# A change to a kernel

A Trainium2 kernel in Tile. Each change is traced through the code before it is run; then its result is given, and at the end why.

## The inputs

From the reference program:

~~~python
D_MODEL = 1024
BATCH = 1
SEQ = 1024
DEPTH = 1
GRID_W = 64
CTX_LEN = 256
HEAD_DIM = 64
A_HEADS = 8
A_KV_HEADS = 2
A_GROUPS = A_HEADS // A_KV_HEADS
B_HEADS = 8
B_KV_HEADS = 2
B_GROUPS = B_HEADS // B_KV_HEADS
WINDOW = 128
BLOCK = 128
ROPE_THETA = 10000.0
D_FF = 2816
CONV_WIDTH = 3
LN_EPS = 1e-5
QK_EPS = 1e-6
N_MOD = 6
DEEPNORM_ALPHA = (2.0 * DEPTH) ** 0.25
DEEPNORM_BETA = (8.0 * DEPTH) ** -0.25
OFF_QA = 0
OFF_KA = OFF_QA + A_HEADS * HEAD_DIM
OFF_VA = OFF_KA + A_KV_HEADS * HEAD_DIM
OFF_QB = OFF_VA + A_KV_HEADS * HEAD_DIM
OFF_KB = OFF_QB + B_HEADS * HEAD_DIM
OFF_VB = OFF_KB + B_KV_HEADS * HEAD_DIM
OFF_GA = OFF_VB + B_KV_HEADS * HEAD_DIM
OFF_GB = OFF_GA + D_MODEL
IN_COLS = OFF_GB + D_MODEL
kernel_name = "hybrid_window_axial_gqa_convffn_dit_layer"
_drawn_inputs = setup_inputs
def setup_inputs(seed: int = 0) -> dict:
    key = jax.random.key(seed)
    ks = jax.random.split(key, 24)
    f32 = jnp.float32
    def normal(k, shape, scale):
        return jax.random.normal(k, shape, f32) * scale
    L = DEPTH
    return {
        "x": normal(ks[0], (BATCH, SEQ, D_MODEL), 1.0),
        "c": normal(ks[1], (BATCH, D_MODEL), 1.0),
        "ctx": normal(ks[2], (BATCH, CTX_LEN, D_MODEL), 1.0),
        "c_ctx": normal(ks[3], (D_MODEL,), 1.0),
        "w_mod": normal(ks[4], (L, D_MODEL, N_MOD * D_MODEL), 0.5 * D_MODEL ** -0.5),
        "b_mod": normal(ks[5], (L, N_MOD * D_MODEL), 0.02),
        "w_in": normal(ks[6], (L, D_MODEL, IN_COLS), D_MODEL ** -0.5),
        "b_in": normal(ks[7], (L, IN_COLS), 0.02),
        "attn_sink": normal(ks[8], (L, A_HEADS), 0.5),
        "q_norm_g": 1.0 + normal(ks[9], (L, HEAD_DIM), 0.05),
        "k_norm_g": 1.0 + normal(ks[10], (L, HEAD_DIM), 0.05),
        "w_branch_a": normal(ks[11], (L, A_HEADS * HEAD_DIM, D_MODEL), (A_HEADS * HEAD_DIM) ** -0.5),
        "w_branch_b": normal(ks[12], (L, B_HEADS * HEAD_DIM, D_MODEL), (B_HEADS * HEAD_DIM) ** -0.5),
        "w_out": normal(ks[13], (L, D_MODEL, D_MODEL), DEEPNORM_BETA * D_MODEL ** -0.5),
        "ln1_g": 1.0 + normal(ks[14], (L, D_MODEL), 0.05),
        "ln1_b": normal(ks[15], (L, D_MODEL), 0.02),
        "w_up": normal(ks[16], (L, D_MODEL, 2 * D_FF), D_MODEL ** -0.5),
        "conv_w": normal(ks[17], (L, CONV_WIDTH, 2 * D_FF), CONV_WIDTH ** -0.5),
        "conv_b": normal(ks[18], (L, 2 * D_FF), 0.02),
        "w_down": normal(ks[19], (L, D_FF, D_MODEL), DEEPNORM_BETA * D_FF ** -0.5),
        "ln2_g": 1.0 + normal(ks[20], (L, D_MODEL), 0.05),
        "ln2_b": normal(ks[21], (L, D_MODEL), 0.02),
    }
def setup_inputs(seed=0):
    import zlib
    import numpy as np
    out = dict(_drawn_inputs(seed))
    spreads = {}
    factors = {'ctx': 8.0,
     'c_ctx': 4.175,
     'b_mod': 6.204,
     'b_in': 8.0,
     'attn_sink': 8.0,
     'q_norm_g': 8.0,
     'k_norm_g': 8.0,
     'w_branch_a': 3.036,
     'ln1_b': 2.857,
     'conv_b': 8.0,
     'ln2_b': 2.756}
    for name, (base, spread) in spreads.items():
        noise = np.random.default_rng([zlib.crc32(name.encode()), seed]).standard_normal(out[name].shape)
        drawn = base * np.exp(spread * noise) if base else spread * noise
        out[name] = jnp.asarray(drawn.astype(out[name].dtype))
    for name, factor in factors.items():
        out[name] = (out[name] * factor).astype(out[name].dtype)
    return out
~~~

## The kernel

This version passes the check below. Parts that the changes do not touch are left out, as marked.

~~~python
from contextlib import ExitStack
import concourse.bass as bass
import concourse.tile as tile
from concourse import mybir
from concourse._compat import with_exitstack
F32 = mybir.dt.float32
R32 = mybir.dt.float32r
AF = mybir.ActivationFunctionType
ALU = mybir.AluOpType
AX = mybir.AxisListType
P = 128
D = 1024
T = 1024
NC = 256
KT = 8
NT = 8
HD = 64
NK = T + NC
FF = 2816
NF = FF // P
GRID = 64
LN_EPS = 1e-5
QK_EPS = 1e-6
ALPHA = 2.0 ** 0.25
HALF = 512
POOL_LO = 3
LAG = 2
SPAN = 0.8
VOFF = 0.0
UHE = lambda nc, gv: nc.vector if gv else nc.gpsimd
WDL = lambda nc: nc.vector
GL = lambda nc: nc.gpsimd
VSPAN = 1.0
VSC = 0, 2
@with_exitstack
def layer_kernel(
    ctx: ExitStack,
    tc: tile.TileContext,
    xT, ctxT, c_row, cc_row, wmodT, bmod, w_kv, w_qa, w_qb, w_g, b_kv, b_qa, b_qb, b_g,
    sink, qg, kg, w_a, w_b, w_out, ln1, ln2, w_up, conv, convb, w_dn,
    rope_c, rope_s, ident_in, mask_in, out,
):
    nc = tc.nc
    PSUM = bass.MemoryType.PSUM
    def split(src, hi, lo, hi_eng, lo_eng):
        if hi_eng is nc.scalar:
            nc.scalar.copy(hi, src)
        elif hi_eng is nc.gpsimd:
            nc.gpsimd.tensor_scalar(out=hi, in0=src, scalar1=1.0, scalar2=0.0, op0=ALU.mult, op1=ALU.add)
        else:
            hi_eng.tensor_copy(hi, src)
        lo_eng.tensor_tensor(out=lo, in0=src, in1=hi.bitcast(F32), op=ALU.subtract)
    def mm3(ps, a, b, start, stop):
        nc.tensor.matmul(ps, a[0], b[0], start=start, stop=False)
        nc.tensor.matmul(ps, a[0], b[1], start=False, stop=False)
        nc.tensor.matmul(ps, a[1], b[0], start=False, stop=stop)
    const = ctx.enter_context(tc.tile_pool(name="const", bufs=1, side="left"))
    def ctile(shape, dt, name):
        return const.tile(shape, dt, tag=name, name=name)
# ... lines 60 to 62 left out
    modc = ctile([P, 48], F32, "modc")
# ... lines 64 to 71 left out
    lnx = ctile([P, 32], F32, "lnx")
    cvw = ctile([P, 2 * NF, 3], F32, "cvw")
    cvb = ctile([P, 2 * NF], F32, "cvb")
    onec = ctile([P, 1], F32, "onec")
    onesf = ctile([P, P], F32, "onesf")
    mhalf = ctile([P, 8], F32, "mhalf")
# ... lines 78 to 80 left out
    hp = tc.alloc_tile_pool(name="hp", bufs=1, side="left", reuse_waits="tile")
    def ht(name, shape=(P, T), dt=F32):
        return hp.tile(list(shape), dt, tag="H", name=name, bufs=19)
    ph1 = tc.alloc_tile_pool(name="ph1", bufs=1, side="right", reuse_waits="tile")
    ps1 = tc.alloc_tile_pool(name="ps1", bufs=8, space=PSUM, reuse_waits="tile")
    def acc_tile(name, dt=F32):
        return ps1.tile([P, 512], dt, tag="acc", name=name)
    ropec = ph1.tile([P, NT, HD], F32, tag="ropec", name="ropec")
    ropes = ph1.tile([P, NT, HD], F32, tag="ropes", name="ropes")
    gcol = ph1.tile([P, 2, HD], F32, tag="gcol", name="gcol")
    def pw(name, shape=(P, 512), dt=F32):
        return ph1.tile(list(shape), dt, tag="pw", name=name, bufs=6)
    def raw(name):
        return ph1.tile([P, 512], F32, tag="raw", name=name, bufs=3)
    def wsplit(wr, nm):
        wh = ph1.tile([P, 512], R32, tag="wp", name=f"wh{nm}", bufs=8)
        wl = ph1.tile([P, 512], R32, tag="wp", name=f"wl{nm}", bufs=8)
        split(wr, wh, wl, nc.scalar, nc.vector)
        return wh, wl
    def bias_tile(src, nm):
        b = ph1.tile([P, 512], F32, tag="bias", name=nm, bufs=2)
        nc.sync.dma_start(b, src.partition_broadcast(P))
        return b
    hTp = tc.alloc_tile_pool(name="hTp", bufs=1, side="right", reuse_waits="tile")
# ... lines 105 to 111 left out
    Q = {}
    acc = [acc_tile(f"q1acc{t}") for t in range(NT)]
    for k in range(KT):
# ... lines 115 to 126 left out
        for j in (0, 1):
            col = j * 8 + k
            junk = ph1.tile([P, D], mybir.dt.bfloat16, tag="junk", name=f"junk{j}_{k}")
# ... lines 130 to 133 left out
        nc.scalar.activation(x, x, AF.Identity, bias=modc[:, k:k + 1], scale=modc[:, 8 + k:9 + k])
        hh = hTp.tile([P, T], R32, tag="hT", name=f"hh{k}", bufs=16)
        hl = hTp.tile([P, T], R32, tag="hT", name=f"hl{k}", bufs=16)
# ... lines 137 to 162 left out
    def bc(ap, H):
        return ap.unsqueeze(1).to_broadcast([P, H, HD])
    def rope(eng, dst, src, H, cs, sn, nm, t1=None, t2=None):
        if t1 is None:
            t1, t2 = pw(f"rt1{nm}"), pw(f"rt2{nm}")
        eng.tensor_tensor(out=t1.rearrange("p (h d) -> p h d", d=HD), in0=src.rearrange("p (h d) -> p h d", d=HD),
                          in1=bc(cs, H), op=ALU.mult)
        sv = src.rearrange("p (h r a f) -> p h r a f", r=2, a=2, f=16)
        tv = t2.rearrange("p (h r a f) -> p h r a f", r=2, a=2, f=16)
        sg = sn.rearrange("p (r a f) -> p r a f", r=2, a=2)
        for a in (0, 1):
            eng.tensor_tensor(out=tv[:, :, :, a, :], in0=sv[:, :, :, 1 - a, :],
                              in1=sg[:, :, a, :].unsqueeze(1).to_broadcast([P, H, 2, 16]), op=ALU.mult)
        eng.tensor_tensor(out=dst, in0=t1, in1=t2, op=ALU.add)
    def gfold(dst, gi, t, eng):
        eng.tensor_tensor(out=dst[:, 0], in0=ropec[:, t], in1=gcol[:, gi], op=ALU.mult)
        sv = ropes[:, t].rearrange("p (r a f) -> p r a f", r=2, a=2)
        gv = gcol[:, gi].rearrange("p (r a f) -> p r a f", r=2, a=2)
        dv = dst[:, 1].rearrange("p (r a f) -> p r a f", r=2, a=2)
        for a in (0, 1):
            eng.tensor_tensor(out=dv[:, :, a, :], in0=sv[:, :, a, :], in1=gv[:, :, 1 - a, :], op=ALU.mult)
    def rms(x3, H, nm, sq=None):
        if sq is None:
            sq = pw(f"sq{nm}")
        nc.scalar.activation(sq.rearrange("p (h d) -> p h d", d=HD), x3, AF.Square)
        ss = ph1.tile([P, 8], F32, tag="ss", name=f"ss{nm}", bufs=2)[:, 0:H]
        nc.vector.tensor_reduce(out=ss, in_=sq.rearrange("p (h d) -> p h d", d=HD), axis=AX.X, op=ALU.add)
        nc.vector.tensor_scalar(out=ss, in0=ss, scalar1=1.0 / HD, scalar2=QK_EPS, op0=ALU.mult, op1=ALU.add)
        nc.gpsimd.tensor_tensor(out=ss, in0=ss, in1=mhalf[:, 0:H], op=ALU.pow)
        nc.vector.tensor_tensor(out=x3, in0=x3, in1=ss.unsqueeze(2).to_broadcast([P, H, HD]), op=ALU.mult)
    def q_evac(br, acc, bias):
        for t in range(NT):
            if t % 2 == 0:
                qq = ht(f"Q{br}_{t}", (P, 2, 512))
            q = qq[:, t % 2]
            if br == 0:
                nc.vector.scalar_tensor_tensor(out=q, in0=acc[t], scalar=0.125, in1=bias, op0=ALU.mult, op1=ALU.add)
            else:
                nc.vector.tensor_tensor(out=q, in0=acc[t], in1=bias, op=ALU.add)
            Q[br, t] = q
    def qpost(br, t):
        q = Q[br, t]
        if br == 0:
            cs, sn = ropec[:, t], ropes[:, t]
        else:
            tb = ph1.tile([P, 2, HD], F32, tag="tb", name=f"tbq{t}", bufs=2)
            gfold(tb, 0, t, nc.gpsimd)
            rms(q.rearrange("p (h d) -> p h d", d=HD), 8, f"q{t}")
            cs, sn = tb[:, 0], tb[:, 1]
        rope(nc.gpsimd if t % 3 == 2 else nc.vector, q, q, 8, cs, sn, f"q{br}_{t}")
# ... lines 213 to 225 left out
    KL = [ht(f"KL{h}", dt=R32) for h in range(4)]
    KC = ht("KC", (P, 4, NC), R32)
    VT = [ht(f"VT{t}", (P, 2, 4, P), R32) for t in range(5)]
    bias_kv = bias_tile(b_kv, "bias_kv")
    def kv_post(t, kv):
# ... lines 231 to 238 left out
        if t < NT:
            tb = ph1.tile([P, 2, HD], F32, tag="tb", name=f"tbk{t}", bufs=2)
# ... lines 241 to 256 left out
    def kv_group(tiles, nm, side):
        acc = {t: acc_tile(f"kvacc{t}") for t in tiles}
        for k in range(KT):
# ... lines 260 to 262 left out
            if NT in tiles:
                cx = ph1.tile([P, NC], F32, tag="cx", name=f"cx{k}", bufs=2)
                nc.sync.dma_start(cx, ctxT[k])
                nc.scalar.activation(cx, cx, AF.Identity, bias=modx[:, k:k + 1], scale=modx[:, 8 + k:9 + k])
                ch = ph1.tile([P, NC], R32, tag="ch", name=f"ch{k}", bufs=4)
                cl = ph1.tile([P, NC], R32, tag="ch", name=f"cl{k}", bufs=4)
# ... lines 269 to 280 left out
        for t in tiles:
            kv = ph1.tile([P, 512], F32, tag="kv", name=f"kv{t}", bufs=6)
# ... lines 283 to 292 left out
    opool = tc.alloc_tile_pool(name="opool", bufs=1, side="right", reuse_waits="tile")
    O = {}
    def otile(br, hf, hl, g):
        key = br, hf, hl, g
        if key not in O:
            O[key] = opool.tile([P, 2, HALF], R32, tag="O", name="O%d%d%d%d" % key, bufs=12)
        return O[key]
    att = tc.alloc_tile_pool(name="att", bufs=1, side="right", reuse_waits="tile")
    ps2 = tc.alloc_tile_pool(name="ps2", bufs=1, space=PSUM, reuse_waits="tile")
    npt = [0]
    maskr = att.tile([P, 2, P], R32, tag="mask", name="maskr")
    mtmp = att.tile([P, 2, P], F32, tag="ot", name="mtmp")
    nc.sync.dma_start(mtmp.rearrange("p a b -> p (a b)"), mask_in)
    nc.vector.tensor_copy(maskr, mtmp)
    def pt_tile(name, dt=F32):
        return ps2.tile([P, 512], dt, tag="pt", name=name, bufs=4)
    def s_tile(name):
        return ps2.tile([P, 512], F32, tag="s", name=name, bufs=3)
    def p_tile(name):
        return att.tile([P, 512], F32, tag="p", name=name, bufs=17)
    def small(name, shape):
        return att.tile(list(shape), F32, tag=name.split("_")[0], name=name,
                        bufs=3 if name[:2] in ("nm", "sm") else 2)
    class Unit:
        def __init__(self, br, i, g):
            self.br, self.i, self.g = br, i, g
            self.nm = f"{br}_{i}_{g}"
            if br == 1:
                self.chunks = [(0, 512), (512, 512)]
                self.kt = list(range(10))
            else:
                w = [j for j in (i - 1, i, i + 1) if 0 <= j < NT]
                self.chunks = [(w[0] * P, len(w) * P)]
                self.kt = w + [8, 9]
            self.nc_ = len(self.chunks) + 1
            self.pc = {}
        def qprep(self):
            nm = self.nm
            q3 = Q[self.br, self.i][:, self.g * 256:(self.g + 1) * 256].rearrange("p (h d) -> p h d", d=HD)
            qs = att.tile([P, 4, P], R32, tag="qs", name=f"qs{nm}", bufs=1)
            split(q3, qs[:, :, 0:HD], qs[:, :, HD:P], nc.gpsimd, nc.gpsimd)
            tr = pt_tile(f"qtr{nm}", R32)
            for h in range(4):
                nc.tensor.transpose(tr[:, h * P:(h + 1) * P], qs[:, h], identr)
            q1 = att.tile([P, 512], R32, tag="q1", name=f"q1{nm}", bufs=2)
            q2 = att.tile([P, 512], R32, tag="q2", name=f"q2{nm}", bufs=2)
            nc.scalar.copy(q1, tr)
            nc.vector.tensor_copy(q2[0:HD], q1[HD:P])
            nc.vector.tensor_copy(q2[HD:P], q1[0:HD])
            self.q = q1, q2
        def qk(self, o, h, ks, stop=True):
            hs = slice(h * P, (h + 1) * P)
            nc.tensor.matmul(o, self.q[0][:, hs], ks, start=True, stop=False)
            nc.tensor.matmul(o, self.q[1][:, hs], ks, start=False, stop=stop)
        def begin(self):
            self.nmx = small(f"nmx_{self.nm}", (P, 4, 3))
            self.sm = small(f"sm_{self.nm}", (P, 4, 3))
        def soft(self, s, p, h, c, W):
            nc.scalar.activation(p, s, AF.Exp, bias=self.nmx[:, h, c:c + 1], accum_out=self.sm[:, h, c:c + 1])
        def lat(self, h, c):
            k0, w = self.chunks[c]
# ... lines 354 to 370 left out
        def cxp(self, pr):
            kh = self.br * 2 + self.g
            c = self.nc_ - 1
            s = s_tile(f"s{self.nm}_x{pr}")
            for a in range(2):
                self.qk(s[:, a * NC:(a + 1) * NC], pr * 2 + a, KC[:, kh])
            nc.vector.reduce_max(self.nmx[:, pr * 2:pr * 2 + 2, c], s.rearrange("p (a b) -> p a b", a=2), axis=AX.X,
                                 negate=True)
            p = p_tile(f"p{self.nm}_x{pr}")
            for a in range(2):
                self.soft(s[:, a * NC:(a + 1) * NC], p[:, a * NC:(a + 1) * NC], pr * 2 + a, c, NC)
                self.pc[pr * 2 + a, c] = p[:, a * NC:(a + 1) * NC]
        def norm(self):
            C = self.nc_
# ... lines 385 to 409 left out
        def score_steps(self):
            steps = [self.begin]
            for pr in range(2):
                for h in (pr * 2, pr * 2 + 1):
                    for c in range(self.nc_ - 1):
                        steps.append(lambda h=h, c=c: self.lat(h, c))
                steps.append(lambda pr=pr: self.cxp(pr))
            steps.append(self.norm)
            return steps
        def pslice(self, h, n):
            if n >= len(self.kt) - 2:
                m = n - len(self.kt) + 2
                return self.pc[h, self.nc_ - 1][:, m * P:(m + 1) * P]
            return self.pc[h, n // 4][:, (n % 4) * P:(n % 4 + 1) * P]
        def value_steps(self):
# ... lines 425 to 428 left out
            def tr_step(n):
# ... lines 430 to 432 left out
                hi = att.tile([P, 512], R32, tag="pth", name=f"pth{nm}_{n}", bufs=4)
                lo = att.tile([P, 512], R32, tag="ptl", name=f"ptl{nm}_{n}", bufs=4)
                npt[0] += 1
                if self.br and npt[0] % POOL_LO == 0:
                    rw = att.tile([P, 512], F32, tag="ptr", name=f"prw{nm}_{n}", bufs=2)
# ... lines 438 to 443 left out
            def av_step(n):
                if n == 0:
                    self.av = ps2.tile([P, 512], F32, tag="av", name=f"av{nm}")
                hi, lo = parts.pop(n)
                v = VT[kt[n] // 2][:, kt[n] % 2, vh]
                nc.tensor.matmul(self.av, v, hi, start=n == 0, stop=False)
                nc.tensor.matmul(self.av, v, lo, start=False, stop=n == last)
            def out_step():
                av = self.av
                up = att.tile([HD, 512], F32, tag="up", name=f"up{nm}", bufs=1)
                nc.scalar.copy(up, av[HD:P])
                ot = att.tile([P, 2, P], F32, tag="ot", name=f"ot{nm}", bufs=1)
                for h in range(2):
                    nc.vector.tensor_tensor(out=ot[h * HD:(h + 1) * HD],
                                            in0=av[0:HD].rearrange("p (a b q) -> p a b q", b=2, q=P)[:, :, h],
                                            in1=up.rearrange("p (a b q) -> p a b q", b=2, q=P)[:, :, h], op=ALU.add)
                hf = self.i // 4
                qs = slice((self.i % 4) * P, (self.i % 4 + 1) * P)
                split(ot, otile(self.br, hf, 0, self.g)[:, :, qs], otile(self.br, hf, 1, self.g)[:, :, qs],
                      nc.gpsimd, nc.gpsimd)
            steps = []
            for n in range(last + 1 + LAG):
                def f(n=n):
                    if n <= last:
                        tr_step(n)
                    if n >= LAG:
                        av_step(n - LAG)
                    if n == last + LAG:
                        out_step()
                steps.append(f)
            return steps
    bT = {}
    def branch_steps(br, wsrc, halves, wpool):
        steps = []
        w = {}
        def ld(f2, key):
            r = wpool.tile([P, 8, P], F32, tag="wraw", name=f"rwb{br}_{key}", bufs=1)
            nc.sync.dma_start(r, wsrc[f2])
            h = wpool.tile([P, 8, P], R32, tag="whl", name=f"hwb{br}_{key}", bufs=2)
            l = wpool.tile([P, 8, P], R32, tag="whl", name=f"lwb{br}_{key}", bufs=2)
            split(r, h, l, nc.gpsimd, nc.gpsimd)
            w[f2] = h, l
        def grp(f, hf, mk):
            if (br, f) not in bT:
                bT[br, f] = ht(f"bT{br}_{f}")
            wh, wl = w[f // 2]
            ps = mk(f"b{br}_{f}_{hf}")
            for j in range(4):
                k = (f % 2) * 4 + j
                a = O[br, hf, 0, j // 2][:, j % 2], O[br, hf, 1, j // 2][:, j % 2]
                mm3(ps, (wh[:, k], wl[:, k]), a, j == 0, j == 3)
            nc.scalar.copy(bT[br, f][:, hf * HALF:(hf + 1) * HALF], ps)
        for f2 in range(4):
            steps.append(lambda f2=f2: ld(f2, f"{f2}_{halves[0]}"))
            for f in (2 * f2, 2 * f2 + 1):
                for hf in halves:
                    steps.append(lambda f=f, hf=hf: grp(f, hf, pt_tile))
        return steps
    units = [Unit(br, i, g) for br in (0, 1) for i in range(NT) for g in range(2)]
    units[0].qprep()
    units[1].qprep()
    fill = []
    nu = len(units)
    vq = []
    for u in range(nu + 1):
        vs = []
        while vq and (vq[0] <= u - 2 or vq[0] >= 16 or u >= 17):
            vs += units[vq.pop(0)].value_steps()
        ss = []
        if u < nu:
            ss = units[u].score_steps()
            if u + 2 < nu:
                ss.append(units[u + 2].qprep)
        if u == 18:
            fill += branch_steps(0, w_a, (0, 1), att)
        if u == 26:
            fill += branch_steps(1, w_b, (0,), att)
        nf = 0
        if u >= 18:
            left = (26 if u < 26 else 33) - u
            nf = -(-len(fill) // left)
        fs = [fill.pop(0) for _ in range(nf)]
        tot = max(len(vs), len(ss), 1)
        seq = []
        for lst, of, sp in ((ss, 0.0, SPAN), (vs, VOFF, VSPAN), (fs, 0.0, 1.0)):
            for n, st_ in enumerate(lst):
                seq.append((of + sp * (n + 0.5) / len(lst), st_))
        for _, st_ in sorted(seq, key=lambda e: e[0]):
            st_()
        if u < nu:
            vq.append(u)
    for st_ in branch_steps(1, w_b, (1,), att):
        st_()
    ps2.release()
    att.release()
    post = tc.alloc_tile_pool(name="post", bufs=1, side="left", reuse_waits="tile")
    ps3 = tc.alloc_tile_pool(name="ps3", bufs=1, space=PSUM, reuse_waits="tile")
    opool.release()
    za = tc.alloc_tile_pool(name="za", bufs=1, side="right", reuse_waits="tile")
    def ta(name, dt=F32):
        return za.tile([P, T], dt, tag="A", name=name, bufs=8)
    def tz(name, dt=F32):
        return za.tile([P, T], dt, tag="Z", name=name, bufs=8)
    def tm(name, dt=F32, w=T):
        return post.tile([P, w], dt, tag="m", name=name, bufs=4)
    def big(name):
        return ps3.tile([P, T], F32, tag="big", name=name, bufs=3)
    def sml(name, w=512):
        return ps3.tile([P, w], F32, tag="sml", name=name, bufs=2)
    def weight(src, nm, n, tag="w", he=None, le=None, bufs=4, rtag="raw", rbufs=2):
        r = post.tile([P, n, P], F32, tag=rtag, name=f"r{nm}", bufs=rbufs)
        nc.sync.dma_start(r, src)
        h = post.tile([P, n, P], R32, tag=tag, name=f"h{nm}", bufs=bufs)
        l = post.tile([P, n, P], R32, tag=tag, name=f"l{nm}", bufs=bufs)
        split(r, h, l, he or nc.gpsimd, le or nc.gpsimd)
        return h, l
    def hsl(hf):
        return slice(hf * HALF, (hf + 1) * HALF)
    def gemm(ps, w, a, n, halves=(0, 1), hook=None):
        for k in range(n):
            for hf in halves:
                s = hsl(hf)
                mm3(ps[:, s], (w[0][:, k], w[1][:, k]), (a[k][0][:, s], a[k][1][:, s]), k == 0, k == n - 1)
                if hook:
                    hook()
    hg = []
    for k in range(KT):
        x = tm(f"xg{k}")
        nc.sync.dma_start(x, xT[k])
        nc.scalar.activation(x, x, AF.Identity, bias=modc[:, k:k + 1], scale=modc[:, 8 + k:9 + k])
        mk = tz if k < 4 else ta
        h, l = mk(f"gh{k}", R32), mk(f"gl{k}", R32)
        split(x, h, l, nc.vector, nc.vector)
        hg.append((h, l))
    csb = tm("csb")
    nc.sync.dma_start(csb, c_row.partition_broadcast(P))
    nc.scalar.activation(csb, csb, AF.Silu)
    late = list(range(16, 48))
    def mods(n):
        for _ in range(min(n, len(late))):
            col = late.pop(0)
            w = tm(f"wml{col}")
            nc.sync.dma_start(w, wmodT[col])
            nc.vector.tensor_tensor_reduce(out=w, in0=w, in1=csb, scale=1.0, scalar=bmc[:, col:col + 1],
                                           op0=ALU.mult, op1=ALU.add, accum_out=modc[:, col:col + 1])
    mrg = []
    for f in range(KT):
        for br in (0, 1):
            w = weight(w_g[br * 8 + f], f"wg{br}_{f}", 8)
            ps = big(f"g{br}_{f}")
            gemm(ps, w, hg, 8)
            sg = tm(f"sg{br}_{f}")
            nc.scalar.activation(sg, ps, AF.Sigmoid, bias=bgc[:, br * 8 + f:br * 8 + f + 1])
            nc.vector.tensor_tensor(out=bT[br, f], in0=bT[br, f], in1=sg, op=ALU.mult)
        m = bT[0, f]
        nc.vector.tensor_tensor(out=m, in0=m, in1=bT[1, f], op=ALU.add)
        mh, ml = ht(f"mh{f}", dt=R32), ht(f"ml{f}", dt=R32)
        split(m, mh, ml, nc.vector, nc.vector)
        mrg.append((mh, ml))
        mods(4)
    nc.vector.tensor_scalar(out=modc[:, 32:40], in0=modc[:, 32:40], scalar1=1.0, scalar2=None, op0=ALU.add)
    nc.vector.tensor_tensor(out=lnx[:, 0:8], in0=ln1c[:, 0:8], in1=modc[:, 32:40], op=ALU.mult)
    nc.vector.tensor_tensor(out=lnx[:, 8:16], in0=ln1c[:, 8:16], in1=modc[:, 32:40], op=ALU.mult)
    nc.vector.tensor_tensor(out=lnx[:, 8:16], in0=lnx[:, 8:16], in1=modc[:, 24:32], op=ALU.add)
    nc.vector.tensor_scalar(out=lnx[:, 16:32], in0=ln1c, scalar1=ALPHA, scalar2=None, op0=ALU.mult)
    def tiny(name):
        return post.tile([P, 8], F32, tag="tiny", name=name, bufs=6)
    def bcast_row(cols, n, nm):
        dg = post.tile([P, 4, P], F32, tag="dg", name=f"dg{nm}", bufs=1)
        nc.vector.tensor_tensor(out=dg[:, 0:n], in0=ident.unsqueeze(1).to_broadcast([P, n, P]),
                                in1=cols.unsqueeze(2).to_broadcast([P, n, P]), op=ALU.mult)
        ps = sml(f"bc{nm}")
        nc.tensor.matmul(ps[:, 0:n * P], onesf, dg[:, 0:n].rearrange("p a b -> p (a b)"), start=True, stop=True)
        return ps[:, 0:n * P]
    def ln_add(zf, zs, zq, s, first, nm, qe, se):
        w = s.stop - s.start
        if first:
            nc.scalar.activation(zq[:, s], zf[:, s], AF.Square)
            nc.gpsimd.tensor_scalar(out=zs[:, s], in0=zf[:, s], scalar1=1.0, scalar2=0.0, op0=ALU.mult, op1=ALU.add)
            return
        q = tm(f"sq{nm}", w=w)
        nc.scalar.activation(q, zf[:, s], AF.Square)
        se.tensor_tensor(out=zs[:, s], in0=zs[:, s], in1=zf[:, s], op=ALU.add)
        qe.tensor_tensor(out=zq[:, s], in0=zq[:, s], in1=q, op=ALU.add)
    def layer_norm(z, zs, zq, s, nm, emit):
        w = s.stop - s.start
        n = w // P
        st = sml(f"st{nm}")
        for t in range(n):
            ts = slice(s.start + t * P, s.start + (t + 1) * P)
            nc.tensor.matmul(st[:, t:t + 1], zs[:, ts], onec, start=True, stop=True)
            nc.tensor.matmul(st[:, n + t:n + t + 1], zq[:, ts], onec, start=True, stop=True)
        mv, m2, rs, mr = (tiny(f"{a}{nm}") for a in ("mv", "m2", "rs", "mr"))
        nc.vector.tensor_scalar(out=mv[:, 0:2 * n], in0=st[:, 0:2 * n], scalar1=1.0 / D, scalar2=None, op0=ALU.mult)
        nc.vector.tensor_tensor(out=m2[:, 0:n], in0=mv[:, 0:n], in1=mv[:, 0:n], op=ALU.mult)
        nc.vector.scalar_tensor_tensor(out=rs[:, 0:n], in0=mv[:, n:2 * n], scalar=LN_EPS, in1=m2[:, 0:n], op0=ALU.add,
                                       op1=ALU.subtract)
        nc.gpsimd.tensor_tensor(out=rs[:, 0:n], in0=rs[:, 0:n], in1=mhalf[:, 0:n], op=ALU.pow)
        nc.vector.tensor_tensor(out=mr[:, 0:n], in0=mv[:, 0:n], in1=rs[:, 0:n], op=ALU.mult)
        rsb = bcast_row(rs[:, 0:n], n, f"r{nm}")
        mrp = bcast_row(mr[:, 0:n], n, f"m{nm}")
        mrs = post.tile([P, HALF], F32, tag="mrs", name=f"mrs{nm}")[:, 0:w]
        nc.scalar.copy(mrs, mrp)
        for f in range(KT):
            zf = z[f][:, s]
            nc.vector.tensor_tensor(out=zf, in0=zf, in1=rsb, op=ALU.mult)
            if f % 2:
                nc.gpsimd.tensor_tensor(out=zf, in0=zf, in1=mrs, op=ALU.subtract)
            else:
                nc.vector.tensor_tensor(out=zf, in0=zf, in1=mrp, op=ALU.subtract)
            emit(f, s)
    z = [None] * KT
    zs, zq = tm("zs1"), tm("zq1")
    full = slice(0, T)
    pss, axs, wts = {}, {}, {}
    def wout_start(f):
        wts[f] = weight(w_out[f], f"wo{f}", 8, tag="w" if f < 6 else "wd")
        z[f] = tz(f"z{f}")
        nc.sync.dma_start(z[f], xT[f])
        nc.gpsimd.tensor_scalar(out=z[f], in0=z[f], scalar1=ALPHA, scalar2=0.0, op0=ALU.mult, op1=ALU.add)
        pss[f] = big(f"y{f}")
    def wout_z(f, s):
        nc.vector.scalar_tensor_tensor(out=z[f][:, s], in0=pss[f][:, s], scalar=modc[:, 16 + f:17 + f],
                                       in1=z[f][:, s], op0=ALU.mult, op1=ALU.add)
        late_ = f >= 5
        ln_add(z[f], zs, zq, s, f == 0, f"a{f}_{s.start}", nc.vector if late_ else nc.gpsimd, nc.gpsimd)
    for f in range(5):
        wout_start(f)
        gemm(pss[f], wts[f], mrg, 8)
        wout_z(f, full)
    for f in (5, 6, 7):
        wout_start(f)
    h2n = []
    def emit1(f, s):
        hf = s.start // HALF
        if hf == 0:
            h2n.append((ht(f"h2h{f}", dt=R32), ht(f"h2l{f}", dt=R32)))
        t = tm(f"h2t{f}_{hf}", w=HALF)
        nc.scalar.activation(t, z[f][:, s], AF.Identity, bias=lnx[:, 8 + f:9 + f], scale=lnx[:, f:f + 1])
        split(t, h2n[f][0][:, s], h2n[f][1][:, s], nc.vector, nc.vector if f % 2 else nc.gpsimd)
        if f % 2:
            nc.gpsimd.tensor_scalar(out=z[f][:, s], in0=z[f][:, s], scalar1=lnx[:, 16 + f:17 + f],
                                    scalar2=lnx[:, 24 + f:25 + f], op0=ALU.mult, op1=ALU.add)
        else:
            nc.scalar.activation(z[f][:, s], z[f][:, s], AF.Identity, bias=lnx[:, 24 + f:25 + f],
                                 scale=lnx[:, 16 + f:17 + f])
    for hf in (0, 1):
        for f in (5, 6, 7):
            gemm(pss[f], wts[f], mrg, 8, halves=(hf,))
            wout_z(f, hsl(hf))
        layer_norm(z, zs, zq, hsl(hf), f"a{hf}", emit1)
    gts, wdn = {}, {}
    pend = []
    cnt = [0]
    def hook():
        cnt[0] += 1
        if pend and cnt[0] % 4 == 0:
            pend.pop(0)()
    def up(j, first):
        cv, pw_ = [], []
        for gv in (0, 1):
            w = weight(w_up[2 * j + gv], f"wu{gv}_{j}", 8, he=UHE(nc, gv), le=nc.vector if gv else nc.gpsimd)
            pw_.append((big(f"u{gv}_{j}"), w))
        if first:
            for hf in (0, 1):
                for gv in (0, 1):
                    gemm(pw_[gv][0], pw_[gv][1], h2n, 8, halves=(hf,))
        for gv in (0, 1):
            ps, w = pw_[gv]
            if not first:
                gemm(ps, w, h2n, 8, hook=hook)
            c = gv * NF + j
            t = tm(f"t{gv}_{j}")
            nc.scalar.activation(t, ps, AF.Identity, bias=cvb[:, c:c + 1], scale=cvw[:, c, 1:2])
            nc.vector.scalar_tensor_tensor(out=t[:, 1:T], in0=ps[:, 0:T - 1], scalar=cvw[:, c, 0:1], in1=t[:, 1:T],
                                           op0=ALU.mult, op1=ALU.add)
            nc.vector.scalar_tensor_tensor(out=t[:, 0:T - 1], in0=ps[:, 1:T], scalar=cvw[:, c, 2:3],
                                           in1=t[:, 0:T - 1], op0=ALU.mult, op1=ALU.add)
            cv.append(t)
        nc.scalar.activation(cv[0], cv[0], AF.Silu)
        nc.vector.tensor_tensor(out=cv[0], in0=cv[0], in1=cv[1], op=ALU.mult)
        gh, gl = ta(f"gth{j}", R32), ta(f"gtl{j}", R32)
        split(cv[0], gh, gl, nc.scalar, GL(nc))
        gts[j] = (gh, gl)
    def wd_load(j, tag):
        wdn[j] = weight(w_dn[j], f"wd{j}", 8, tag=tag, he=nc.scalar, le=WDL(nc), rtag="rawd", rbufs=1)
    def y_mm(ps, f, js, s, start, stop):
        for n, j in enumerate(js):
            mm3(ps, (wdn[j][0][:, f], wdn[j][1][:, f]), (gts[j][0][:, s], gts[j][1][:, s]), start and n == 0,
                stop and n == len(js) - 1)
    def accum(f, s, ps):
        nc.vector.scalar_tensor_tensor(out=z[f][:, s], in0=ps, scalar=modc[:, 40 + f:41 + f], in1=z[f][:, s],
                                       op0=ALU.mult, op1=ALU.add)
    def chunk(f, hf, js):
        ps = sml(f"y{js[0]}_{f}_{hf}")
        y_mm(ps, f, js, hsl(hf), True, True)
        accum(f, hsl(hf), ps)
    for j in range(NF):
        up(j, j == 0)
        if j % 2 == 1:
            while pend:
                pend.pop(0)()
            if j < NF - 4:
                for jj in (j - 1, j):
                    wd_load(jj, "wd")
                cnt[0] = -8
                pend += [lambda f=f, hf=hf, js=[j - 1, j]: chunk(f, hf, js) for f in range(KT) for hf in (0, 1)]
    for n, j in enumerate(range(NF - 4, NF)):
        wd_load(j, "wd" if n < 2 else "w")
    zs2, zq2 = tm("zs2"), tm("zq2")
    def emit2(f, s):
        w = s.stop - s.start
        t = tm(f"of{f}_{s.start}", w=w)
        nc.scalar.activation(t, z[f][:, s], AF.Identity, bias=ln2c[:, 8 + f:9 + f], scale=ln2c[:, f:f + 1])
        nc.sync.dma_start(out[f][:, s], t)
    js = list(range(NF - 4, NF))
    for si, s in enumerate((slice(0, 512), slice(512, 768), slice(768, 1024))):
        w = s.stop - s.start
        for f in range(0, KT, 2):
            ps = big(f"yl{f}_{s.start}")
            for a in (0, 1):
                y_mm(ps[:, a * 512:a * 512 + w], f + a, js, s, True, True)
                accum(f + a, s, ps[:, a * 512:a * 512 + w])
                ln_add(z[f + a], zs2, zq2, s, f + a == 0, f"b{f + a}_{s.start}", nc.vector, nc.gpsimd)
        layer_norm(z, zs2, zq2, s, f"b{si}", emit2)
    ps3.release()
    za.release()
    post.release()
    hp.release()
def _arrange(i):
    import numpy as np
    def A(a):
        return np.ascontiguousarray(a)
# ... lines 777 to 780 left out
    b_in = np.asarray(i["b_in"])[0]
    w_up = np.asarray(i["w_up"])[0]
    w_dn = np.asarray(i["w_down"])[0]
    qa = np.arange(0, 512)
    qb = np.arange(768, 1280)
    kv = np.concatenate([np.arange(512, 640), np.arange(1280, 1408), np.arange(640, 768), np.arange(1408, 1536)])
    def col(v):
        return np.asarray(v).reshape(-1, P).T
    def tiles(w):
        k, n = w.shape
        return w.reshape(k // P, P, n // P, P).transpose(2, 1, 0, 3)
    def pair(w):
        t = tiles(w)
        return t.reshape(4, 2, P, 4, P).transpose(0, 2, 1, 3, 4).reshape(4, P, 8, P)
    up = tiles(w_up)
    up = np.stack([up[:NF], up[NF:]], 1).reshape(2 * NF, P, 8, P)
# ... lines 797 to 806 left out
    big = np.float32(-(2.0 ** 100))
# ... lines 808 to 818 left out
        w_g=A(tiles(w_in[:, 1536:])),
# ... lines 820 to 826 left out
        w_a=A(pair(np.asarray(i["w_branch_a"])[0])),
        w_b=A(pair(np.asarray(i["w_branch_b"])[0])),
        w_out=A(tiles(np.asarray(i["w_out"])[0])),
        ln1=A(np.concatenate([col(np.asarray(i["ln1_g"])[0]), col(np.asarray(i["ln1_b"])[0])], 1)),
        ln2=A(np.concatenate([col(np.asarray(i["ln2_g"])[0]), col(np.asarray(i["ln2_b"])[0])], 1)),
        w_up=A(up),
        conv=A(cw.reshape(3, 2 * NF, P).transpose(2, 1, 0)),
        convb=A(col(np.asarray(i["conv_b"])[0])),
        w_dn=A(dn),
# ... lines 836 to 841 left out
def kernel(**inputs):
# ... lines 843 to 849 left out
    for name, a in _arrange(inputs).items():
        arrays[f"in_{name}_dram"] = a
        args[name] = nc.dram_tensor(f"in_{name}_dram", a.shape, _mybir.dt.from_np(a.dtype), kind="ExternalInput").ap()
    out = nc.dram_tensor("out_0_dram", (KT, P, T), _mybir.dt.float32, kind="ExternalOutput").ap()
# ... lines 854 to 859 left out
~~~

## The check

Each version is built for the chip and then run in the instruction-level simulator with its race detector on. The run must end, and the outputs must be finite and agree with the reference within bounds. A version can fail by a data race, a semaphore race, a deadlock, NaN or inf, wrong values, a read of memory that it has not written, or a refusal by the build. The simulator fills memory that was never written with NaN and refuses most reads of bytes that still belong to an earlier tile. Tile gives a tile its slot at its first write; tiles of one tag take their slots in the order in which the code first writes them, while other ready work may be reordered; a deadlock over slots is found when the kernel is built.

## Change 1, to the kernel above

~~~diff
--- before.py
+++ after.py
@@ -26,10 +26,17 @@
 POOL_LO = 3
 LAG = 2
 SPAN = 0.8
+SPLIT_F = 4
+LN1_D = 3500.0, 2500.0, 1000.0
+LN2_D = 3500.0, 2500.0, 1000.0
+LN2_S = slice(0, 512), slice(512, 768), slice(768, 1024)
+YD = 5000.0, 2200.0
+LN1_S = slice(0, 512), slice(512, 768), slice(768, 1024)
 VOFF = 0.0
-UHE = lambda nc, gv: nc.vector if gv else nc.gpsimd
-WDL = lambda nc: nc.vector
-GL = lambda nc: nc.gpsimd
+UHE = "scalar", "scalar"
+ULE = "gpsimd", "vector"
+WDL = "vector"
+GL = "vector"
 VSPAN = 1.0
 VSC = 0, 2
 @with_exitstack
@@ -609,7 +616,7 @@
     def tiny(name):
         return post.tile([P, 8], F32, tag="tiny", name=name, bufs=6)
     def bcast_row(cols, n, nm):
-        dg = post.tile([P, 4, P], F32, tag="dg", name=f"dg{nm}", bufs=1)
+        dg = tm(f"dg{nm}", w=HALF).rearrange("p (a b) -> p a b", b=P)
         nc.vector.tensor_tensor(out=dg[:, 0:n], in0=ident.unsqueeze(1).to_broadcast([P, n, P]),
                                 in1=cols.unsqueeze(2).to_broadcast([P, n, P]), op=ALU.mult)
         ps = sml(f"bc{nm}")
@@ -625,93 +632,114 @@
         nc.scalar.activation(q, zf[:, s], AF.Square)
         se.tensor_tensor(out=zs[:, s], in0=zs[:, s], in1=zf[:, s], op=ALU.add)
         qe.tensor_tensor(out=zq[:, s], in0=zq[:, s], in1=q, op=ALU.add)
-    def layer_norm(z, zs, zq, s, nm, emit):
+    pend = []
+    clock = [0.0]
+    def tick(n):
+        clock[0] += n
+        while pend and clock[0] >= pend[0][0]:
+            d, fn = pend.pop(0)
+            clock[0] -= d
+            fn()
+        if not pend:
+            clock[0] = 0.0
+    def drain():
+        while pend:
+            pend.pop(0)[1]()
+        clock[0] = 0.0
+    def ln_steps(z, zs, zq, s, nm, emit, first, gap, each):
         w = s.stop - s.start
         n = w // P
-        st = sml(f"st{nm}")
-        for t in range(n):
-            ts = slice(s.start + t * P, s.start + (t + 1) * P)
-            nc.tensor.matmul(st[:, t:t + 1], zs[:, ts], onec, start=True, stop=True)
-            nc.tensor.matmul(st[:, n + t:n + t + 1], zq[:, ts], onec, start=True, stop=True)
         mv, m2, rs, mr = (tiny(f"{a}{nm}") for a in ("mv", "m2", "rs", "mr"))
-        nc.vector.tensor_scalar(out=mv[:, 0:2 * n], in0=st[:, 0:2 * n], scalar1=1.0 / D, scalar2=None, op0=ALU.mult)
-        nc.vector.tensor_tensor(out=m2[:, 0:n], in0=mv[:, 0:n], in1=mv[:, 0:n], op=ALU.mult)
-        nc.vector.scalar_tensor_tensor(out=rs[:, 0:n], in0=mv[:, n:2 * n], scalar=LN_EPS, in1=m2[:, 0:n], op0=ALU.add,
-                                       op1=ALU.subtract)
-        nc.gpsimd.tensor_tensor(out=rs[:, 0:n], in0=rs[:, 0:n], in1=mhalf[:, 0:n], op=ALU.pow)
-        nc.vector.tensor_tensor(out=mr[:, 0:n], in0=mv[:, 0:n], in1=rs[:, 0:n], op=ALU.mult)
-        rsb = bcast_row(rs[:, 0:n], n, f"r{nm}")
-        mrp = bcast_row(mr[:, 0:n], n, f"m{nm}")
-        mrs = post.tile([P, HALF], F32, tag="mrs", name=f"mrs{nm}")[:, 0:w]
-        nc.scalar.copy(mrs, mrp)
-        for f in range(KT):
+        bcs = []
+        def stats():
+            st = sml(f"st{nm}")
+            for t in range(n):
+                ts = slice(s.start + t * P, s.start + (t + 1) * P)
+                nc.tensor.matmul(st[:, t:t + 1], zs[:, ts], onec, start=True, stop=True)
+                nc.tensor.matmul(st[:, n + t:n + t + 1], zq[:, ts], onec, start=True, stop=True)
+            nc.vector.tensor_scalar(out=mv[:, 0:2 * n], in0=st[:, 0:2 * n], scalar1=1.0 / D, scalar2=None,
+                                    op0=ALU.mult)
+            nc.vector.tensor_tensor(out=m2[:, 0:n], in0=mv[:, 0:n], in1=mv[:, 0:n], op=ALU.mult)
+            nc.vector.scalar_tensor_tensor(out=rs[:, 0:n], in0=mv[:, n:2 * n], scalar=LN_EPS, in1=m2[:, 0:n],
+                                           op0=ALU.add, op1=ALU.subtract)
+            nc.gpsimd.tensor_tensor(out=rs[:, 0:n], in0=rs[:, 0:n], in1=mhalf[:, 0:n], op=ALU.pow)
+            nc.vector.tensor_tensor(out=mr[:, 0:n], in0=mv[:, 0:n], in1=rs[:, 0:n], op=ALU.mult)
+        def cast():
+            for a, c in (("r", rs), ("m", mr)):
+                o = post.tile([P, HALF], F32, tag="mrs", name=f"{a}b{nm}", bufs=2)[:, 0:w]
+                nc.scalar.copy(o, bcast_row(c[:, 0:n], n, f"{a}{nm}"))
+                bcs.append(o)
+        def apply(f):
             zf = z[f][:, s]
-            nc.vector.tensor_tensor(out=zf, in0=zf, in1=rsb, op=ALU.mult)
-            if f % 2:
-                nc.gpsimd.tensor_tensor(out=zf, in0=zf, in1=mrs, op=ALU.subtract)
-            else:
-                nc.vector.tensor_tensor(out=zf, in0=zf, in1=mrp, op=ALU.subtract)
+            nc.vector.tensor_tensor(out=zf, in0=zf, in1=bcs[0], op=ALU.mult)
+            e = nc.gpsimd if f % 2 else nc.vector
+            e.tensor_tensor(out=zf, in0=zf, in1=bcs[1], op=ALU.subtract)
             emit(f, s)
+        return [(first, stats), (gap, cast)] + [(gap if f == 0 else each, lambda f=f: apply(f)) for f in range(KT)]
     z = [None] * KT
     zs, zq = tm("zs1"), tm("zq1")
     full = slice(0, T)
-    pss, axs, wts = {}, {}, {}
+    wts = {}
     def wout_start(f):
-        wts[f] = weight(w_out[f], f"wo{f}", 8, tag="w" if f < 6 else "wd")
+        wts[f] = weight(w_out[f], f"wo{f}", 8, tag="w" if f < SPLIT_F + 2 else "wd", he=nc.scalar, le=nc.vector)
         z[f] = tz(f"z{f}")
         nc.sync.dma_start(z[f], xT[f])
         nc.gpsimd.tensor_scalar(out=z[f], in0=z[f], scalar1=ALPHA, scalar2=0.0, op0=ALU.mult, op1=ALU.add)
-        pss[f] = big(f"y{f}")
-    def wout_z(f, s):
-        nc.vector.scalar_tensor_tensor(out=z[f][:, s], in0=pss[f][:, s], scalar=modc[:, 16 + f:17 + f],
-                                       in1=z[f][:, s], op0=ALU.mult, op1=ALU.add)
-        late_ = f >= 5
-        ln_add(z[f], zs, zq, s, f == 0, f"a{f}_{s.start}", nc.vector if late_ else nc.gpsimd, nc.gpsimd)
-    for f in range(5):
+    def wout_z(f, s, ps):
+        nc.vector.scalar_tensor_tensor(out=z[f][:, s], in0=ps, scalar=modc[:, 16 + f:17 + f], in1=z[f][:, s],
+                                       op0=ALU.mult, op1=ALU.add)
+        ln_add(z[f], zs, zq, s, f == 0, f"a{f}_{s.start}", nc.vector if f >= SPLIT_F else nc.gpsimd, nc.gpsimd)
+    for f in range(SPLIT_F):
         wout_start(f)
-        gemm(pss[f], wts[f], mrg, 8)
-        wout_z(f, full)
-    for f in (5, 6, 7):
+        ps = big(f"y{f}")
+        gemm(ps, wts[f], mrg, 8)
+        wout_z(f, full, ps)
+    for f in range(SPLIT_F, KT):
         wout_start(f)
     h2n = []
     def emit1(f, s):
-        hf = s.start // HALF
-        if hf == 0:
+        w = s.stop - s.start
+        if s.start == 0:
             h2n.append((ht(f"h2h{f}", dt=R32), ht(f"h2l{f}", dt=R32)))
-        t = tm(f"h2t{f}_{hf}", w=HALF)
+        t = tm(f"h2t{f}_{s.start}", w=w)
         nc.scalar.activation(t, z[f][:, s], AF.Identity, bias=lnx[:, 8 + f:9 + f], scale=lnx[:, f:f + 1])
         split(t, h2n[f][0][:, s], h2n[f][1][:, s], nc.vector, nc.vector if f % 2 else nc.gpsimd)
+    def mm_ticked(o, w, a, s, n=KT):
+        for k in range(n):
+            mm3(o, (w[0][:, k], w[1][:, k]), (a[k][0][:, s], a[k][1][:, s]), k == 0, k == n - 1)
+            tick((s.stop - s.start) / 0.8)
+    for si, s in enumerate(LN1_S):
+        w = s.stop - s.start
+        for f in range(SPLIT_F, KT, 2):
+            ps = big(f"y{f}_{si}")
+            for a in (0, 1):
+                o = ps[:, a * HALF:a * HALF + w]
+                mm_ticked(o, wts[f + a], mrg, s)
+                wout_z(f + a, s, o)
+        pend += ln_steps(z, zs, zq, s, f"a{si}", emit1, *LN1_D)
+    gts, wdn, ups = {}, {}, {}
+    def up_start(j, gv, tag="w"):
+        if (j, gv) not in ups:
+            w = weight(w_up[2 * j + gv], f"wu{gv}_{j}", 8, tag=tag, he=getattr(nc, UHE[gv]), le=getattr(nc, ULE[gv]))
+            ups[j, gv] = big(f"u{gv}_{j}"), w, set()
+        return ups[j, gv]
+    def up_mm(j, gv, slices):
+        ps, w, done = up_start(j, gv)
+        for s in slices:
+            if s.start not in done:
+                mm_ticked(ps[:, s], w, h2n, s)
+                done.add(s.start)
+    def zscale(f):
         if f % 2:
-            nc.gpsimd.tensor_scalar(out=z[f][:, s], in0=z[f][:, s], scalar1=lnx[:, 16 + f:17 + f],
+            nc.gpsimd.tensor_scalar(out=z[f], in0=z[f], scalar1=lnx[:, 16 + f:17 + f],
                                     scalar2=lnx[:, 24 + f:25 + f], op0=ALU.mult, op1=ALU.add)
         else:
-            nc.scalar.activation(z[f][:, s], z[f][:, s], AF.Identity, bias=lnx[:, 24 + f:25 + f],
-                                 scale=lnx[:, 16 + f:17 + f])
-    for hf in (0, 1):
-        for f in (5, 6, 7):
-            gemm(pss[f], wts[f], mrg, 8, halves=(hf,))
-            wout_z(f, hsl(hf))
-        layer_norm(z, zs, zq, hsl(hf), f"a{hf}", emit1)
-    gts, wdn = {}, {}
-    pend = []
-    cnt = [0]
-    def hook():
-        cnt[0] += 1
-        if pend and cnt[0] % 4 == 0:
-            pend.pop(0)()
-    def up(j, first):
-        cv, pw_ = [], []
+            nc.scalar.activation(z[f], z[f], AF.Identity, bias=lnx[:, 24 + f:25 + f], scale=lnx[:, 16 + f:17 + f])
+    def up_conv(j):
+        cv = []
         for gv in (0, 1):
-            w = weight(w_up[2 * j + gv], f"wu{gv}_{j}", 8, he=UHE(nc, gv), le=nc.vector if gv else nc.gpsimd)
-            pw_.append((big(f"u{gv}_{j}"), w))
-        if first:
-            for hf in (0, 1):
-                for gv in (0, 1):
-                    gemm(pw_[gv][0], pw_[gv][1], h2n, 8, halves=(hf,))
-        for gv in (0, 1):
-            ps, w = pw_[gv]
-            if not first:
-                gemm(ps, w, h2n, 8, hook=hook)
+            up_mm(j, gv, [slice(0, HALF), slice(HALF, T)])
+            ps = ups.pop((j, gv))[0]
             c = gv * NF + j
             t = tm(f"t{gv}_{j}")
             nc.scalar.activation(t, ps, AF.Identity, bias=cvb[:, c:c + 1], scale=cvw[:, c, 1:2])
@@ -723,10 +751,10 @@
         nc.scalar.activation(cv[0], cv[0], AF.Silu)
         nc.vector.tensor_tensor(out=cv[0], in0=cv[0], in1=cv[1], op=ALU.mult)
         gh, gl = ta(f"gth{j}", R32), ta(f"gtl{j}", R32)
-        split(cv[0], gh, gl, nc.scalar, GL(nc))
+        split(cv[0], gh, gl, nc.scalar, getattr(nc, GL))
         gts[j] = (gh, gl)
     def wd_load(j, tag):
-        wdn[j] = weight(w_dn[j], f"wd{j}", 8, tag=tag, he=nc.scalar, le=WDL(nc), rtag="rawd", rbufs=1)
+        wdn[j] = weight(w_dn[j], f"wd{j}", 8, tag=tag, he=nc.scalar, le=getattr(nc, WDL), rtag="rawd", rbufs=1)
     def y_mm(ps, f, js, s, start, stop):
         for n, j in enumerate(js):
             mm3(ps, (wdn[j][0][:, f], wdn[j][1][:, f]), (gts[j][0][:, s], gts[j][1][:, s]), start and n == 0,
@@ -738,16 +766,27 @@
         ps = sml(f"y{js[0]}_{f}_{hf}")
         y_mm(ps, f, js, hsl(hf), True, True)
         accum(f, hsl(hf), ps)
-    for j in range(NF):
-        up(j, j == 0)
+    for j, gv in ((0, 0), (0, 1), (1, 0)):
+        up_start(j, gv, "wd" if j else "w")
+    for s in (slice(0, HALF),) + LN1_S[1:]:
+        for j, gv in ((0, 0), (0, 1), (1, 0)):
+            up_mm(j, gv, [s])
+            if s.stop == T:
+                ups[j, gv][2].add(HALF)
+                if gv or j:
+                    drain()
+                    up_conv(j) if j == 0 else None
+    for f in range(KT):
+        zscale(f)
+    for j in range(1, NF):
+        up_conv(j)
         if j % 2 == 1:
-            while pend:
-                pend.pop(0)()
+            drain()
             if j < NF - 4:
                 for jj in (j - 1, j):
                     wd_load(jj, "wd")
-                cnt[0] = -8
-                pend += [lambda f=f, hf=hf, js=[j - 1, j]: chunk(f, hf, js) for f in range(KT) for hf in (0, 1)]
+                pend += [(YD[1] if f or hf else YD[0], lambda f=f, hf=hf, js=[j - 1, j]: chunk(f, hf, js))
+                         for f in range(KT) for hf in (0, 1)]
     for n, j in enumerate(range(NF - 4, NF)):
         wd_load(j, "wd" if n < 2 else "w")
     zs2, zq2 = tm("zs2"), tm("zq2")
@@ -757,15 +796,20 @@
         nc.scalar.activation(t, z[f][:, s], AF.Identity, bias=ln2c[:, 8 + f:9 + f], scale=ln2c[:, f:f + 1])
         nc.sync.dma_start(out[f][:, s], t)
     js = list(range(NF - 4, NF))
-    for si, s in enumerate((slice(0, 512), slice(512, 768), slice(768, 1024))):
+    for si, s in enumerate(LN2_S):
         w = s.stop - s.start
         for f in range(0, KT, 2):
             ps = big(f"yl{f}_{s.start}")
             for a in (0, 1):
-                y_mm(ps[:, a * 512:a * 512 + w], f + a, js, s, True, True)
-                accum(f + a, s, ps[:, a * 512:a * 512 + w])
+                o = ps[:, a * 512:a * 512 + w]
+                for n, j in enumerate(js):
+                    y_mm(o, f + a, [j], s, n == 0, n == len(js) - 1)
+                    if n % 2:
+                        tick(2 * w / 0.8)
+                accum(f + a, s, o)
                 ln_add(z[f + a], zs2, zq2, s, f + a == 0, f"b{f + a}_{s.start}", nc.vector, nc.gpsimd)
-        layer_norm(z, zs2, zq2, s, f"b{si}", emit2)
+        pend += ln_steps(z, zs2, zq2, s, f"b{si}", emit2, *LN2_D)
+    drain()
     ps3.release()
     za.release()
     post.release()
~~~

### Trace

1. The diff in order.
   - Constants: `UHE`, `ULE`, `WDL` and `GL` become engine names. `LN1_S` is three slices (512, 256, 256 columns). `LN1_D` is 3500, 2500, 1000.
   - `bcast_row`: `dg` moves from its own tag to tag `m` (4 slots of 4 KiB).
   - `layer_norm` becomes `ln_steps`, a list of deferred closures in `pend`, fired by `tick`. `mrs` gets 2 buffers.
   - `wout`: four f's run whole, and four run per slice into `big` tiles (2 PSUM banks each).
   - `up` becomes `up_start`, `up_mm` and `up_conv`. The first three up tiles run slice by slice, then `zscale`.
   - `y` tail: ticks and a deferred final LN, closed by `drain()`.

2. Engines and operands. `getattr(nc, UHE[gv])` gives `nc.scalar`, so `split` takes `nc.scalar.copy`. The low parts run on gpsimd or vector over SBUF tiles. In the changed code PSUM is read by `accum`, `wout_z`, `stats`, the conv lines and `nc.scalar.copy(o, bcast_row(...))`, all on vector or scalar. In `apply`, gpsimd reads `bcs[1]`, an SBUF tile. The Trainium skill states that GpSimd cannot reach PSUM; no new operand breaks that.

3. Space. Dropping `dg` frees 2 KiB and the second `mrs` buffer adds 2 KiB, so `post` does not grow. PSUM stays at 3 × 2 + 2 = 8 banks.

4. Tag `m`: can four slots lock up? `zs1` and `zq1` hold two until the last LN1 stats. The others (`sq…`, `dg`, `h2t…`) are each consumed within a few lines of the same closure or call. `up_conv` needs two live tiles, which the other two slots cover. The final phase repeats this with `zs2` and `zq2`. No cycle appears.

5. Tags `w` and `wd`, four slots each, two per weight. `wts[4]` and `wts[5]` fill `w`; `wts[6]` and `wts[7]` fill `wd`. All are last read in slice si=2. `up_start` then takes `w` for (0,0) and (0,1) and `wd` for (1,0), each behind those reads. (1,1) takes `w` in `up_conv(1)`, after (0,0) is finished. `wd_load` for j=0 and 1 follows the last read of (1,0). Slots turn over in order.

6. Tag `big`: u0_0, u1_0 and u0_1 hold all three buffers. `up_conv(0)` consumes the first two before (1,1) is written, and the deferred LN uses only `sml`. `tiny` has 6 slots; rs and mr of one slice are last read in `cast`, ahead of the next slice's stats. `mrs` pairs likewise end at apply 7 before the next cast.

7. PSUM groups: within one bank the 512:768 group finishes all 8 k before 768:1024 starts. The second `start` clears bits over the bank, but the finished group's data stays, as the Trainium skill says only bits are cleared. Sound.

8. Is every `h2n` slice written in program order before `up_mm` reads it? The writer is `emit1`, called from `apply(f)`, fired only by `tick` or `drain`. The reader is `mm_ticked(ps[:, s], w, h2n, s)`, where `tick((s.stop - s.start) / 0.8)` comes after each k. One LN list costs 3500 + 2500 + 2500 + 7 × 1000 = 15500.

9. Clock from the end of si=0, where `pend` had been empty and the clock was 0.
   - si=1: 4 f's × 8 k × 320 = 10240. LN0 is at apply 1 (9500).
   - si=2: total 20480. LN0 ended at 15500, and LN1 stats fired by 19000. LN1's list was already in `pend` before LN0 ended, so no reset happens.
   - After si=2 the LN2 list is appended. LN1 ends at 31000, and LN2's apply i is due at 39500 + 1000i.

10. First trip of the up loop, slice 0:512: reads start at 20480, past 15500, so all eight `h2n` entries exist and those columns are written. Ticks of 640 × 8 × 3 = 15360 bring the clock to 35840. Middle trip, 512:768: reads start at 35840, past 31000, so LN1 is complete. Three tiles × 2560 bring the clock to 43520.

11. Last trip, 768:1024, tile (0,0). At 43520, apply 4 (due 43500) has fired. The ticks after k=0 to 5 give 43840, 44160, 44480, 44800, 45120, 45440. Apply 5 (due 44500) fires after k=3, before k=5 is issued. Apply 6 is due at 45500, and 45440 is 60 short. The k=6 matmuls are therefore issued before `emit1(6, 768:1024)`. Apply 6 fires only after k=6, at 45760. Apply 7 is due at 46500, while the tick after k=7 gives only 46080.

12. Could a drain intervene? The code is `up_mm(j, gv, [s])`, then `if s.stop == T`, then `if gv or j: drain()`. For (0,0) both are 0, so no drain runs before or right after it. The drain comes after (0,1)'s `up_mm`, whose ticks fire apply 7 after its k=1 (46720), before its own k=7. Only (0,0) suffers. `done` already holds 768, so `up_conv(0)` never recomputes.

13. What do those two matmul groups read? `h2h6`, `h2l6`, `h2h7` and `h2l7` are `hp` tiles of tag `H`, whose slots came at their first write, to columns 0:512; 512:768 followed in LN1. Columns 768:1024 have no writer earlier in program order. Tile derives waits from earlier accesses, so the later `emit1` write becomes a write after the read, not its producer. The bytes belong to whichever tile held the slot before, or were never written. With `bufs=19` shared by Q, KL, bT and mrg tiles, a reused slot is likely; either way the read has no valid data.

14. Remaining places: `zscale` follows the drain, hence all LN1 reads of z. In the j loop the drain at each odd j precedes the next `pend +=`, and the last chunks drain at j=19. The final `drain()` precedes `ps3.release()`. No further fault in the printed lines.

15. Forecast: no slot cycle or illegal operand was found ahead of it. The emission order is fixed in Python by exact numbers, so on every schedule the (0,0) matmuls at k=6 and k=7 on columns 768:1024 read `h2n` bytes that have not been written. The simulator should refuse that read, ahead of any comparison of values.

Verdict before the run: it reads memory that it has not written, or goes out of bounds (chance of passing: 4 in 100).

### Result

The version read memory that it had not written, or went out of bounds.

~~~text
RuntimeError: Attempt to read data for sbuf tensor h2h6_10020 (id: 1714) accessed memory that's potentially conflicting with
  - mh4_8944 (line 90, id: 1590)
~~~

## Trying a fix

Steps 11 and 13 found this fault: `h2h6_10020` (id 1714) is the k=6 operand, and `mh4_8944` (line 90, id 1590) is its slot's earlier tile. The repair must emit LN2's leftover applies before (0,0) reads columns 768:1024; draining at that trip's head keeps every earlier overlap.

~~~diff
--- before.py
+++ after.py
@@ -770,4 +770,6 @@
         up_start(j, gv, "wd" if j else "w")
     for s in (slice(0, HALF),) + LN1_S[1:]:
+        if s.stop == T:
+            drain()
         for j, gv in ((0, 0), (0, 1), (1, 0)):
             up_mm(j, gv, [s])
~~~

At the head of the last trip only applies 5, 6 and 7 of LN2 remain, so the drain writes columns 768:1024 of `h2n[5]` to `h2n[7]` ahead of all three tiles' matmuls. The later drain finds an empty list. No tile or PSUM bank is added; each `h2t` needs one `m` slot, and `zs1` and `zq1` are already spent. The remaining risk is a fault in the final phase that this refusal hid. Chance of passing: 88 in 100.

The patched version passed the check.

The pass confirms that the applies left at the last trip caused the refusal, and no hidden fault appeared; the patched version was not run on a chip. It cures the fault. "must emit LN2's leftover applies" asks slightly much: apply 5 already fired after k=3, so only 6 and 7 were late. The patch gives up deferring these three past (0,0)'s first matmuls. The first two trips still rest on the clock's count (`LN1_D`, `LN1_S`, `SPLIT_F` and the ticks), which holds as step 10 shows; popping `pend` until the slice's applies are out would guard them if those numbers change.

## Why change 1 failed

The deciding rule comes from the code: `emit1` writes `h2n` only when `tick` or `drain` pops its `apply(f)`, yet `up_mm` reads `h2n` without testing for that. In the kernel before the change, `layer_norm(...)` was called inline, and both halves were finished before `up` started.

On a chip (not run) the code settles that the harm is real. The write comes later in the program, so it cannot feed these matmuls, and `u0_0` would be summed from old bytes.

The trace in hindsight. The forecast was right. Step 11 decided it, and its count (45440 against 45500) recounts correctly.

Step 12: "`done` already holds 768, so `up_conv(0)` never recomputes" gives the wrong entry. `up_conv` tests starts 0 and 512, and those entries skip the work.

Step 9: "LN1 stats fired by 19000" and "LN0 ended at 15500" are due times; with ticks of 320 they fire at 19200 and 15680. Its "LN1 ends at 31000" is a due time too; with ticks of 640 it fires at 31360. The finding does not change.

For `h2h6`, the first result settles step 13's doubt over whose bytes were read: they were `mh4`'s. It also shows that the build raised no slot deadlock. The pass of the patched version agrees with step 14, which found no further fault.

To carry over. When producers are moved into closures fired by a simulated clock, find for each consumer, down to the last k of the last slice, the tick at which each write is emitted, and check that every write is emitted before the first read of its bytes, whether by that count, a drain or a guard.
